# A change to a kernel

A Trainium2 kernel in raw Bass. Each change is traced through the code before it is run; then its result is given, and at the end why.

## The inputs

From the reference program:

~~~python
D_MODEL = 1024
BATCH = 1
SEQ = 1024
DEPTH = 1
D_MIX = D_MODEL
C_CONV = D_MIX // 4
C_POOL = D_MIX // 4
C_ATTN = D_MIX - C_CONV - C_POOL
DIFF_HEADS = 4
DIFF_HEAD_DIM = C_ATTN // (2 * DIFF_HEADS)
CONV_WIDTH = 31
POOL_WINDOWS = (2, 4, 8, 16)
POOL_GROUP = C_POOL // len(POOL_WINDOWS)
N_IN = 2 * C_CONV + C_POOL + 3 * C_ATTN
N_EXPERT_GROUPS = 4
EXPERTS_PER_GROUP = 4
N_EXPERTS = N_EXPERT_GROUPS * EXPERTS_PER_GROUP
D_EXPERT = D_MODEL // 4
MOE_TOP_K = 2
ATTN_BLOCK = 128
NORM_EPS = 1e-6
DEPTH_2 = 2
PLE_DIM = 256
EPS = 1e-6
MLA_HEADS = 4
MLA_Q_RANK = 384
MLA_KV_RANK = 256
MLA_NOPE = 128
MLA_ROPE = 64
MLA_V = 128
MLA_WIDTH = MLA_HEADS * MLA_V
ROPE_THETA = 10000.0
Q_BLOCK = 128
GLA_HEADS = 4
GLA_DK = 64
GLA_DV = 128
GLA_WIDTH = GLA_HEADS * GLA_DV
GLA_GATE_RANK = 16
GLA_TAU = 16.0
GLA_CHUNK = 64
D_MIX_2 = MLA_WIDTH + GLA_WIDTH
D_IN = sum(IN_SPLITS)
_drawn_inputs = setup_inputs
def setup_inputs(seed=0):
    out = dict(first_inputs(seed))
    for name, value in second_inputs(seed + 1).items():
        if name != "x":
            out[name + "_2"] = value
    return out
def setup_inputs(seed=0):
    import zlib
    import numpy as np
    out = dict(_drawn_inputs(seed))
    spreads = {}
    factors = {'conv_b': 3.333,
     'conv_ln_g': 4.686,
     'conv_ln_b': 5.549,
     'conv_pw_b': 3.004,
     'pool_scale': 4.021,
     'q_norm_g': 4.034,
     'k_norm_g': 3.552,
     'attn_sub_norm_g': 2.822,
     'router_g_b': 7.978,
     'router_e_b': 8.0,
     'ln_mix_2': 3.304,
     'mla_q_norm_2': 8.0,
     'mla_kv_norm_2': 8.0,
     'gla_b_gate_fwd_2': 4.463,
     'gla_b_gate_bwd_2': 4.271,
     'gla_out_norm_2': 6.697,
     'ple_norm_2': 8.0,
     'final_norm_2': 2.791}
    for name, (base, spread) in spreads.items():
        noise = np.random.default_rng([zlib.crc32(name.encode()), seed]).standard_normal(out[name].shape)
        drawn = base * np.exp(spread * noise) if base else spread * noise
        out[name] = __import__('jax').numpy.asarray(drawn.astype(out[name].dtype))
    for name, factor in factors.items():
        out[name] = (out[name] * factor).astype(out[name].dtype)
    return out
~~~

## The kernel

This version passes the check below. Parts that the changes do not touch are left out, as marked.

~~~python
from contextlib import ExitStack
import numpy as np
import concourse.bass as bass
from concourse import mybir
F32 = mybir.dt.float32
F32R = mybir.dt.float32r
I32 = mybir.dt.int32
U32 = mybir.dt.uint32
ALU = mybir.AluOpType
ACT = mybir.ActivationFunctionType
AX = mybir.AxisListType
ds = bass.ds
P = 128
S = 1024
D = 1024
NT = S // P
KD = D // P
HALF = 512
# ... lines 19 to 22 left out
DH = 64
# ... lines 24 to 31 left out
LAYERS = 2
C_CQ, C_CKV, C_KR, C_GA, C_GQ, C_GK, C_GV, C_LR, C_GG = 0, 384, 640, 704, 1216, 1472, 1728, 2240, 2272
CH = 64
NCH = S // CH
# ... lines 36 to 39 left out
L_MIX, L_PLE, L_QN, L_KVN, L_GB, L_GO = 0, 8, 16, 19, 21, 25
# ... lines 41 to 64 left out
def settle(eng, semaphore):
    eng.sem_inc(semaphore, 1)
def accumulate(pe, o, pairs):
    last = len(pairs) - 1
    for i, (l, r) in enumerate(pairs):
        mm = pe.matmul(o, l, r, start=(i == 0), stop=(i == last))
    return mm
def accumulate_split(pe, o, parts, before=None):
    last = len(parts) - 1
    for i, (lh, ll, rh, rl) in enumerate(parts):
        if before is not None:
            before(i)
        pe.matmul(o, lh, rh, start=(i == 0), stop=False)
        pe.matmul(o, lh, rl, start=False, stop=False)
        mm = pe.matmul(o, ll, rh, start=False, stop=(i == last))
    return mm
def program(nc, A, out, UPTO=99, dbg=None):
    ctx = ExitStack()
    with ctx:
        def sb(name, shape, dt=F32):
            return ctx.enter_context(nc.sbuf_tensor(name, shape, dt))
        def sem(name):
            return ctx.enter_context(nc.semaphore(name))
        def sems(name, n):
            return [sem(f"{name}{i}") for i in range(n)]
        big = -(-nc.sbuf_base // 32) * 32
        H = sb("H", [P, NT, D])
        HT = sb("HT", [P, KD, S])
        MIX = sb("MIX", [P, KD, S])
# ... lines 94 to 99 stand in the diff
        WTr = nc.alloc_sbuf_tensor_at("WT_lo", [P, 2, KD, HALF], F32R, offset=big + 3 * row + 4 * 4 * KD * P)
        X_at = big + 3 * row + 4 * 4 * KD * P + 4 * 2 * KD * HALF
        WF_at, WT_at = big + 3 * row, big + 3 * row + 4 * 4 * KD * P
        WFr = nc.alloc_sbuf_tensor_at("WF_lo", [P, 4, KD, P], F32R, offset=WF_at)
        wb_hi = nc.alloc_sbuf_tensor_at("WB_hi", [P, 3, KD, P], F32R, offset=X_at)
# ... lines 105 to 111 stand in the diff
        ident = sb("ident", [P, P])
        ones = sb("ones", [P, P])
        vec1 = sb("vec1", [P, NV1])
        vec2 = sb("vec2", [P, LAYERS + 1, NV2])
        vl = sb("vl", [P, NV2])
        kc = sb("kc", [P, NK])
        eps = sb("eps", [P, 1])
        mhalf = sb("mhalf", [P, 8])
# ... lines 120 to 131 stand in the diff
            return ps[:, b, at:at + n]
# ... lines 133 to 138 stand in the diff
        HTf = HT[:, :, :].rearrange("p k t -> p (k t)")
        MXf = MIX[:, :, :].rearrange("p k t -> p (k t)")
        WTf = WT[:, :, :, :].rearrange("p s k n -> p (s k n)")
        WFf = WF[:, :, :, :].rearrange("p s k n -> p (s k n)")
        def slot(flat, i, n=1):
            return flat[:, i * S:(i + n) * S]
        u_pad = Hf[:, 0:2108].rearrange("p (c t) -> p c t", c=2)
        y_cv = Hf[:, 2108:4156].rearrange("p (c t) -> p c t", c=2)
        sq_cv = Hf[:, 0:2048].rearrange("p (c t) -> p c t", c=2)
# ... lines 148 to 152 left out
        r_cv = MXf[:, 0:1024]
# ... lines 154 to 162 left out
        on = xn[:, 0, 0:384].rearrange("p (b q) -> p b q", b=3)
# ... lines 164 to 214 left out
        hg = MXf[:, 4096:6144].rearrange("p (b n) -> p b n", b=2)
        hgT = MXf[:, 6144:8192].rearrange("p (b k n) -> p b k n", b=2, k=KD)
# ... lines 217 to 240 stand in the diff
        rtmp = WFf[0:64, 1280:1792]
        p_tok = slot(WFf, 0, 2).rearrange("p (t c) -> p t c", t=NT)
        wpp = slot(WFf, 2, 2).rearrange("p (c n) -> p c n", c=2)
        pT = slot(X, 4, 2).rearrange("p (c t) -> p c t", c=2)
# ... lines 245 to 251 stand in the diff
        for pair in range(2):
            UNITS += [("gq", pair, C_GQ + pair * P, P), ("gk", pair, C_GK + pair * P, P)]
# ... lines 254 to 257 left out
        NU = len(UNITS)
        UI = {(k, i): u for u, (k, i, _, _) in enumerate(UNITS)}
        W_DMAS = [2 if k == "kl" else 1 for k, _, _, _ in UNITS]
        W_SOFAR = [sum(W_DMAS[v] for v in range(u % 2, u + 1, 2)) for u in range(NU)]
        W_LAYER = [sum(W_DMAS[s::2]) for s in range(2)]
        FILLS = [("p", 0, j) for j in range(8)]
# ... lines 264 to 274 left out
        n_tp, n_ht = sem("n_tp"), sem("n_ht")
        pool_chain, dve_chain, act_chain = sem("pool_chain"), sem("dve_chain"), sem("act_chain")
        b_w, b_ready, b_evac = sems("b_w", 3), sem("b_ready"), sems("b_evac", 2)
        p_ready = sem("p_ready")
        c_w, c_ready, c_evac = sems("c_w", 2), sem("c_ready"), sem("c_evac")
# ... lines 280 to 287 stand in the diff
            sem(n) for n in ("qz_ready", "s_ready", "s_max", "s_neg", "e_ready", "a_ready", "t_ready", "at_evac",
                             "o_ready", "o_cp", "o_n", "ot_ready", "ot_evac", "qz_zero"))
        wo_w, wo_ready, wo_evac = sems("wo_w", 2), sem("wo_ready"), sem("wo_evac")
        xn_st = sems("xn_st", 2)
# ... lines 292 to 297 left out
        m_tab, m_tok, m_dst = sem("m_tab"), sem("m_tok"), sem("m_dst")
        m_xt, m_ht, m_gu, m_sg, m_act, m_at, m_aT, m_dn, m_y = (
            sem(n) for n in ("m_xt", "m_ht", "m_gu", "m_sg", "m_act", "m_at", "m_aT", "m_dn", "m_y"))
        h_in = sem("h_in")
        comb = sem("comb")
# ... lines 303 to 308 stand in the diff
        for h in range(4):
# ... lines 310 to 317 left out
        l_ms, l_r, l_c = sem("l_ms"), sem("l_r"), sem("l_c")
        wh_ready, wl_ready, mx_hi, mx_lo = sem("wh_ready"), sem("wl_ready"), sem("mx_hi"), sem("mx_lo")
        uw, f_ready, f_evac = sems("uw", 2), sem("f_ready"), sems("f_evac", 2)
# ... lines 321 to 327 stand in the diff
            if t < NT:
                act.wait_ge(*ready(t))
                if squares is None:
                    act.wait_ge(n_tp, N * NT + (t + 1))
# ... lines 332 to 340 left out
        def nt_pool(pool, chain, N, scale=False):
# ... lines 342 to 350 left out
        def nt_pe(pe, N, t):
            pe.wait_ge(n_xn, N * NT + (t + 1))
            pe.wait_ge(n_ht, N * NT + (t + 1))
            for c in range(KD):
                tp = pe.transpose(bank(2 + 2 * (t % 2) + c // 4, P, (c % 4) * P), xn[:, t % 2, c * P:(c + 1) * P], ident[:, :])
            tp.then_inc(n_tp, 1)
        def nt_dve(dve, N, t, gain, to=HT):
            dve.wait_ge(n_tp, N * NT + (t + 3))
            for c in range(2):
                g = gain[:, 4 * c:4 * c + 4].unsqueeze(2).to_broadcast([P, 4, P])
                o = dve.tensor_tensor(to[:, 4 * c:4 * c + 4, t * P:(t + 1) * P], quads(2 + 2 * (t % 2) + c), g, ALU.mult)
            o.then_inc(n_ht, 1)
        def ht_ready(N, tiles=NT):
            return N * NT + (2 + tiles)
# ... lines 365 to 426 left out
        def layers(eng, layer):
            if UPTO < 90:
                layer(0)
            else:
                with eng.Fori(0, LAYERS) as L:
# ... lines 432 to 437 stand in the diff
            eng.drain().then_inc(dbgsem, 1)
        def locals_():
# ... lines 440 to 442 left out
        def _(sp):
# ... lines 444 to 543 left out
            def layer(L):
# ... lines 545 to 552 left out
                for u, (kind, i, c0, n) in enumerate(UNITS):
                    if u >= 2:
# ... lines 555 to 560 stand in the diff
                        up_weights(0)
                    if kind == "kl":
                        for to, c, m in ((0, C_KR, 64), (64, C_LR, 32)):
                            sp.dma_start(WF[:, 1 - u % 2, :, to:to + m], win[:, :, c:c + m]).then_inc(u_w[u % 2], 16)
# ... lines 565 to 577 stand in the diff
                    sp.wait_ge(f_ready, L * NF + FI[("p", h - 2, 7)] + 1)
                    up_weights(h)
                sp.wait_ge(f_ready, L * NF + FI[("v", 6, 0)] + 1)
                sp.dma_start(WT[:, 1, :, :], A["w_out_2"][ds(L, 1), :, HALF:D].rearrange("a (k p) c -> p (a k) c", p=P)).then_inc(wo_w[1], 16)
# ... lines 582 to 604 left out
        def _(pool):
# ... lines 606 to 626 left out
            for c in range(2):
# ... lines 628 to 635 left out
                for lo, ww in ((0, wA), (64, wB)):
# ... lines 637 to 641 left out
                    last = pool.tensor_tensor(pp[r, 2 * PADP:W0], ww[r, 2 * PADP:W0], pp[r, 2 * PADP:W0], ALU.subtract)
# ... lines 643 to 736 left out
            def layer(L):
# ... lines 738 to 754 stand in the diff
                pool.memset(HT[64:P, 5, :], 0.0).then_inc(hz_ready, 1)
# ... lines 756 to 764 left out
        def _(act):
# ... lines 766 to 812 left out
            for c in range(2):
                for half in range(2):
                    n = 2 * c + half
# ... lines 816 to 834 stand in the diff
                act.activation(MIX[:, m, half * HALF:(half + 1) * HALF], bank(n), ACT.Identity, bias=vec1[:, V_PB + m:V_PB + m + 1]).then_inc(pw_evac, 1)
# ... lines 836 to 896 left out
            def expert_act(i, o):
# ... lines 898 to 907 left out
                if has(i, o - 1):
                    act.wait_ge(m_dn, t)
                    wait_past(act, m_sc[p], i * 16 + 16 * ((o - 1) // 2))
                    act.activation(yb[:, p, :], psf[:, 6 * HALF:8 * HALF], ACT.Copy).then_inc(m_y, 1)
# ... lines 912 to 914 left out
            for half in range(2):
# ... lines 916 to 926 stand in the diff
                        hs = slice(half * HALF, (half + 1) * HALF)
                        act.wait_ge(u_ready, L * 2 * NU + 2 * u + half + 1)
# ... lines 929 to 946 left out
                        if kind in ("cq", "ckv"):
                            if (kind, i) == ("cq", 0):
                                act.wait_ge(*gla(L, "q", 3))
                            if (kind, i) == ("ckv", 0):
                                act.wait_ge(hz_ready, L * 2 + 1)
                            if (kind, i) == ("ckv", 1):
                                act.wait_ge(*gla(L, "done", 3))
                            to, sq = (c_q, sq_q) if kind == "cq" else (c_kv, sq_kv)
# ... lines 955 to 960 stand in the diff
                        act.wait_ge(*gla(L, "k", h - 1))
                    for half in range(2):
                        hs, bias = slice(half * HALF, (half + 1) * HALF), vl[:, L_GB + h:L_GB + h + 1]
# ... lines 964 to 968 left out
                def exps(h):
# ... lines 970 to 974 left out
                    act.activation(la, la, ACT.Exp, scale=1 / 16.0)
                    act.activation(cum, cum, ACT.Exp, scale=1 / 16.0)
# ... lines 977 to 990 stand in the diff
                    if h >= 1:
# ... lines 992 to 1051 left out
                for g in range(STEPS):
# ... lines 1053 to 1063 left out
                    if 1 <= g <= 4 * NT:
                        q = g - 1
                        G = q // 4
# ... lines 1067 to 1103 left out
                for u in range(2 * NT):
# ... lines 1105 to 1107 left out
                    if 2 <= u < 6:
                        weights_hi(3, 2 * (u - 2))
# ... lines 1110 to 1115 stand in the diff
            if UPTO < 90:
                return finish_debug(act)
        @block.tensor
        def _(pe):
# ... lines 1120 to 1159 left out
            for c in range(2):
                for half in range(2):
# ... lines 1162 to 1176 stand in the diff
            pe.wait_ge(pw_evac, 4)
            for g in range(NB + 5):
# ... lines 1179 to 1294 left out
            for t in range(NT - 1):
                nt_pe(pe, 2, t)
            def layer(L):
# ... lines 1298 to 1320 stand in the diff
                        pe.wait_ge(*gla(L, "kvc", h - 1))
                    for half in range(2):
                        mm = pe.matmul(bank(2 + half), wgs[:, h, :], lrz[:, half * HALF:(half + 1) * HALF], start=True, stop=True)
                    mm.then_inc(g_pe, 1)
                def inner(h):
# ... lines 1326 to 1335 stand in the diff
                    for t in range(NT):
                        tp = pe.transpose(bank(6 + t // 4, P, (t % 4) * P), la[:, t * P:(t + 1) * P], ident[:, :])
                    tp.then_inc(g_pe, 1)
# ... lines 1339 to 1349 stand in the diff
                    for t in range(NT):
                        ts = slice(t * P, (t + 1) * P)
                        mm = accumulate(pe, bank(6 + t // 4, P, (t % 4) * P), [(gv[h % 2][:, ts], Af[:, ts]), (gv[h % 2][:, ts], Ab[:, ts]),
# ... lines 1353 to 1391 left out
                def fill(f):
# ... lines 1393 to 1408 left out
                    else:
                        G = h
# ... lines 1411 to 1457 left out
                for n in range(2):
                    pe.wait_ge(wl_ready, L * 4 * KD + W_1 + (n + 1) * KD)
                    for t in range(NT):
# ... lines 1461 to 1467 stand in the diff
                        if u >= NT + 2 and UPTO > 13:
                            nt_pe(pe, L * 2 + 3, t - 2)
                    if n == 0:
                        pe.wait_ge(p_in, L * 32 + 32)
                        for b in range(4):
                            for t in range(4):
                                tp = pe.transpose(bank(2 + b, P, t * P), p_tok[:, 4 * (b % 2) + t, (b // 2) * P:(b // 2 + 1) * P], ident[:, :])
# ... lines 1475 to 1479 left out
                for n in range(2):
                    pe.wait_ge(wl_ready, L * 4 * KD + W_1 + (n + 3) * KD)
                    for t in range(NT):
# ... lines 1483 to 1489 stand in the diff
                        accumulate(pe, bank(6 + u % 2), [(pT[:, c, t * P:(t + 1) * P], wpp[:, c, n * HALF:(n + 1) * HALF]) for c in range(2)]).then_inc(pg_ready, 1)
# ... lines 1491 to 1498 left out
        def _(dve):
# ... lines 1500 to 1550 left out
            for n in range(2 * NT + 2):
# ... lines 1552 to 1570 left out
                if n >= 2:
# ... lines 1572 to 1574 left out
                    dve.tensor_scalar(to[:, :, (q % NT) * P:(q % NT + 1) * P], quads(2 + q % 2), vec1[:, gc:gc + 1], None, ALU.mult).then_inc(c_tev, 1)
            convolve(TAPS)
# ... lines 1577 to 1593 stand in the diff
            dve.wait_ge(idready, 4)
# ... lines 1595 to 1757 left out
            for t in range(NT):
                dve.wait_ge(x_in[t], 64)
                dve.tensor_tensor(H[:, t, :], H[:, t, :], y_tok[0][t], ALU.add).then_inc(comb, 1)
# ... lines 1761 to 1769 stand in the diff
            dve.wait_ge(iotas, 3)
# ... lines 1771 to 1774 left out
            def layer(L):
                hc = Chain(dve, dve_chain, L * (PER or 0) + base)
# ... lines 1777 to 1783 stand in the diff
                def gate(h):
# ... lines 1785 to 1793 left out
                    dve.tensor_tensor(chunks(gt), cc, refs.unsqueeze(2).to_broadcast([P, NCH, CH]), ALU.subtract)
# ... lines 1795 to 1806 stand in the diff
                    for par, to in ((0, q_even), (1, q_odd)):
                        v = lambda a: a.rearrange("p (t c i) -> p t c i", t=NT, c=2)[:, :, par, :]
                        o = dve.tensor_tensor(v(to), v(cum), v(q), ALU.mult)
# ... lines 1810 to 1815 stand in the diff
                            o = dve.copy_predicated(to[:, b * HALF:(b + 1) * HALF].rearrange("p (t i) -> p t i", t=4),
                                                    mask.bitcast(U32).unsqueeze(1).to_broadcast([P, 4, P]), quads(2 + 2 * d + b))
# ... lines 1818 to 1830 left out
                def finish(h):
# ... lines 1832 to 1834 left out
                    for half in range(2):
                        hs = slice(half * HALF, (half + 1) * HALF)
                        o = dve.tensor_tensor(sqg[:, hs], bank(6 + half), sqg[:, hs], ALU.mult)
                    hc.link(o)
                    dve.scalar_tensor_tensor(out=MIX[:, 4 + h, :], in0=sqg, scalar=vl[:, L_GO:L_GO + 1], in1=MIX[:, 4 + h, :], op0=ALU.mult, op1=ALU.mult).then_inc(g_dve, 1)
                def rotate(to, src, hs, tmp):
                    dve.tensor_tensor(tmp, src[64:P, :], rope[64:P, hs], ALU.mult)
                    hc.link(dve.tensor_tensor(to[0:64, hs], src[0:64, :], rope[0:64, hs], ALU.mult))
# ... lines 1843 to 1849 stand in the diff
                    causal(h)
                    scan_states(h)
# ... lines 1852 to 1862 left out
                def fill(f):
# ... lines 1864 to 1873 left out
                    else:
                        mm = MIX[:, h // 2, (h % 2) * HALF:(h % 2 + 1) * HALF]
                        o = dve.tensor_tensor(mm, bank(f % 2), mm, ALU.mult)
                    o.then_inc(f_evac[f % 2], 1)
                def weights_lo(i, k):
                    n = i % 2
# ... lines 1880 to 1886 stand in the diff
                    fill(f)
                f = 8
                for g in range(STEPS):
# ... lines 1890 to 1904 left out
                    if 1 <= g <= 4 * NT:
                        q = g - 1
                        G = q // 4
# ... lines 1908 to 1910 left out
                        dve.tensor_copy(PT[G % 2][:, 0:4, (q % 4) * P:(q % 4 + 1) * P], quads(6)).then_inc(a_tev[0], 1)
                    if g >= STEPS - KD:
                        weights_lo(0, g - (STEPS - KD))
                if UPTO <= 12:
# ... lines 1915 to 1920 stand in the diff
                        mix_lo(0, u + 2)
# ... lines 1922 to 1940 left out
                for u in range(2 * NT):
# ... lines 1942 to 1947 left out
                    if n == 1:
                        o.then_inc(h_in, 1)
                    if 2 <= u < 6:
# ... lines 1951 to 1965 stand in the diff
def kernel(**inputs):
# ... lines 1967 to 1977 left out
~~~

## The check

Each version is built for the chip and then run in the instruction-level simulator with its race detector on. The run must end, and the outputs must be finite and agree with the reference within bounds. A version can fail by a data race, a semaphore race, a deadlock, NaN or inf, wrong values, a read of memory that it has not written, or a refusal by the build. The simulator fills memory that was never written with NaN and refuses most reads of bytes that still belong to an earlier tile.

## Change 1, to the kernel above

~~~diff
--- before.py
+++ after.py
@@ -94,6 +94,8 @@
         WF = sb("WF", [P, 4, KD, P])
         WT = sb("WT", [P, 2, KD, HALF])
         X = sb("X", [P, 10240])
+        xn = sb("xn", [P, 2, D])
+        assert nc.sbuf_base == big + 4 * (3 * KD * S + 4 * KD * P + 2 * KD * HALF + 10240 + 2 * D)
         row = 4 * KD * S
         HTr = nc.alloc_sbuf_tensor_at("HT_hi", [P, KD, S], F32R, offset=big + row)
         MIXr = nc.alloc_sbuf_tensor_at("MIX_lo", [P, KD, S], F32R, offset=big + 2 * row)
@@ -105,7 +107,8 @@
         wc_hi = [nc.alloc_sbuf_tensor_at("WQ_hi", [P, KD, HALF], F32R, offset=X_at + 4 * 4 * S),
                  nc.alloc_sbuf_tensor_at("WK_hi", [P, KD, HALF], F32R, offset=WF_at), WTr[:, 1, :, :]]
         w_hi = [nc.alloc_sbuf_tensor_at(f"W_hi{i}", [P, KD, HALF], F32R, offset=X_at + 4 * KD * P * i) for i in (0, 6)]
-        assert nc.sbuf_base == X_at + 4 * 10240
+        wu_hi = nc.alloc_sbuf_tensor_at("WU_hi", [P, 2, KD, P], F32R, offset=X_at + 4 * 9 * S)
+        Hr = nc.alloc_sbuf_tensor_at("H_lo", [P, NT, KD, P], F32R, offset=big)
         w1_hi = [nc.alloc_sbuf_tensor_at("W1a_hi", [P, KD, HALF], F32R, offset=X_at), None]
         w1_hi[1] = (nc.alloc_sbuf_tensor_at("W1b_hi", [P, 6, HALF], F32R, offset=WF_at + 4 * KD * P),
                     nc.alloc_sbuf_tensor_at("W1c_hi", [P, 2, HALF], F32R, offset=X_at + 4 * 5 * S))
@@ -120,12 +123,13 @@
         ss = sb("ss", [P, 8])
         rs = sb("rs", [P, 8])
         stat = sb("stat", [P, 64])
-        xn = sb("xn", [P, 2, D])
         rope_w = sb("rope", [P, S + PADP])
         rope = rope_w[:, 0:S]
         shared = sb("shared", [P, 1280])
-        lamt = sb("lamt", [P, 4, DH])
-        pwb = sb("pwb", [P, 2, P])
+        small = sb("small", [P, 512])
+        lamt = small[:, 0:4 * DH].rearrange("p (i d) -> p i d", i=4)
+        pwb = small[:, 256:512].rearrange("p (c n) -> p c n", c=2)
+        marks = sb("marks", [P, 48])
         ps = ctx.enter_context(nc.psum_tensor("ps", [P, 8, HALF], F32))
         psf = ps[:, :, :].rearrange("p b n -> p (b n)")
         def bank(b, n=HALF, at=0):
@@ -133,6 +137,7 @@
         def quads(b):
             return ps[:, b, :].rearrange("p (c n) -> p c n", n=P)
         xn_dram = nc.dram_tensor("xn_dram", (S, D), F32).ap()
+        h_dram = nc.dram_tensor("h_dram", (S, D), F32).ap()
         y_dram = nc.dram_tensor("y_dram", (2 * S, D), F32).ap()
         slot_dram = nc.dram_tensor("slot_dram", (MTILES * P, 4), I32).ap()
         Hf = H[:, :, :].rearrange("p t d -> p (t d)")
@@ -217,24 +222,24 @@
         q_dup = [slot(X, 0), slot(X, 1)]
         k_dup = [slot(X, 2), slot(X, 3)]
         cum, la, gt, q_in, sqg = (slot(X, i) for i in range(4, 9))
-        wgs = X[:, 9 * S:9 * S + 4 * P].rearrange("p (h n) -> p h n", h=4)
-        refs, lasts, decay = (X[:, 9 * S + 512 + 16 * i:9 * S + 528 + 16 * i] for i in range(3))
-        k_in = MIX[:, 1, :]
+        wgs = small[:, :].rearrange("p (h n) -> p h n", h=4)
+        refs, lasts, decay = (marks[:, 16 * i:16 * i + 16] for i in range(3))
+        kf, kb = slot(WTf, 0), slot(WTf, 1)
         q_even, q_odd = slot(WTf, 2), slot(WTf, 3)
         kv = slot(WTf, 4, 2).rearrange("p (c v) -> p c v", c=NCH)
         st = slot(WTf, 6, 2).rearrange("p (c v) -> p c v", c=NCH)
-        ks, Af, Ab = (MIX[:, i, :] for i in (0, 2, 3))
+        ks_even, ks_odd, Af, Ab = (MIX[:, i, :] for i in range(4))
         gv = [slot(WFf, 2), slot(WFf, 3)]
-        lrz = xn[:, 0, :]
+        lrz = xn[:, 1, :]
         reset = shared[:, 0:S]
         mask_f, mask_b = shared[:, S:S + P], shared[:, S + P:S + 2 * P]
-        y_tok = [[slot(MXf, t) for t in range(NT)], [slot(WTf, t) for t in range(NT)]]
+        y_tok = [[slot(X, t) for t in range(NT)], [slot(WTf, t) for t in range(NT)]]
         c_q = [slot(X, i) for i in range(3)]
         c_kv = [slot(X, 3), slot(X, 4)]
         kr = slot(X, 5)
-        sq_q = [slot(X, 6), slot(X, 7), xn[:, 0, :]]
+        sq_q = [slot(X, 6), slot(X, 7), slot(WTf, 0)]
         sq_kv = [xn[:, 1, :], slot(X, 8)]
-        r_q, r_kv = slot(X, 9), slot(X, 6)
+        r_q, r_kv = slot(WTf, 4), slot(X, 6)
         PT = [WTf[:, 4 * S:8 * S].rearrange("p (k q) -> p k q", k=KD), X[:, 6 * S:10 * S].rearrange("p (k q) -> p k q", k=KD)]
         uq = [WFf[:, o:o + 768].rearrange("p (k n) -> p k n", k=3) for o in (2048, 0)]
         ukv = [WFf[:, o + 768:o + 1280].rearrange("p (k n) -> p k n", k=2) for o in (2048, 0)]
@@ -245,7 +250,7 @@
         sgp = slot(WFf, 0).rearrange("p (b n) -> p b n", b=2)
         fgain = rope[:, :]
         krr = slot(X, 8)
-        kr0 = xn[0:64, 1, :]
+        kr0 = xn[64:P, 1, :]
         pos_i = X[:, 7 * S:8 * S].bitcast(I32)
         ang, turns = slot(X, 8), slot(X, 9)
         UNITS = [("kl", 0, C_KR, 96)]
@@ -280,8 +285,8 @@
         c_red, c_rs, c_qn, c_tp, c_tev = (sem(n) for n in ("c_red", "c_rs", "c_qn", "c_tp", "c_tev"))
         cv_dve, pool_d = sem("cv_dve"), sem("pool_d")
         pl_ready, pl_evac = sem("pl_ready"), sem("pl_evac")
-        ln_mu, ln_xc, ln_sq, ln_var, ln_sd, ln_n, ln_ys, pw_ready, pw_evac = (
-            sem(n) for n in ("ln_mu", "ln_xc", "ln_sq", "ln_var", "ln_sd", "ln_n", "ln_ys", "pw_ready", "pw_evac"))
+        ln_pe, ln_dve, ln_act = sem("ln_pe"), sem("ln_dve"), sem("ln_act")
+        pw_ready, pw_evac = sem("pw_ready"), sem("pw_evac")
         lam_e, padded = sem("lam_e"), sem("padded")
         pw_in = sem("pw_in")
         qz_ready, s_ready, s_max, s_neg, e_ready, a_ready, t_ready, at_evac, o_ready, o_cp, o_n, ot_ready, ot_evac, qz_zero = (
@@ -303,6 +308,9 @@
         v2_in, vl_ready, row_in, rope_set = (
             sem(n) for n in ("v2_in", "vl_ready", "row_in", "rope_set"))
         z_ready, lz_ready, hz_ready, wg_in, kr_done = (sem(n) for n in ("z_ready", "lz_ready", "hz_ready", "wg_in", "kr_done"))
+        uh_ready, ul_ready = sem("uh_ready"), sem("ul_ready")
+        v_tp, v_ev = sem("v_tp"), sem("v_ev")
+        h_st, h_back = sems("h_st", 2), sem("h_back")
         u_w, u_ready, u_evac = sems("u_w", 2), sem("u_ready"), sems("u_evac", 2)
         g_pe, g_act, g_dve = sem("g_pe"), sem("g_act"), sem("g_dve")
         GLA_STEPS = {g_pe: [("z", 0)], g_act: [("t", 0), ("e", 0)], g_dve: [("d", 0), ("k", 0), ("q", 0)]}
@@ -321,7 +329,6 @@
         a_s, a_neg, a_e, a_p, a_t, a_tev = sem("a_s"), sem("a_neg"), sem("a_e"), sem("a_p"), sems("a_t", 2), sems("a_tev", 2)
         p_in, p_tp, p_ev, pg_ready, pg_sg, pg_evac = sem("p_in"), sem("p_tp"), sem("p_ev"), sem("pg_ready"), sem("pg_sg"), sem("pg_evac")
         f_out, out_st = sem("f_out"), sem("out_st")
-        dbgsem, dbgdma = sem("dbgsem"), sem("dbgdma")
         settled = sem("settled")
         block = ctx.enter_context(nc.Block())
         def nt_act(act, N, t, ready, stored=None, squares=None, scale=True):
@@ -432,6 +439,8 @@
                     layer(L)
         def unit_evac(L, u, half):
             return L * NU + (u + 2)
+        def mx_at(L, j, t):
+            return L * 3 * NT + (2 * NT + j * NT + t + 1)
         def fill_evac(L, f):
             return L * (NF // 2) + (f // 2 + 2)
         def finish_debug(eng):
@@ -555,6 +564,10 @@
                         sp.wait_ge(u_ready, L * 2 * NU + 2 * (u - 1))
                         settle(sp, settled)
                     if u == 1:
+                        for t in range(NT):
+                            sp.wait_ge(h_in, L * NT + (t + 1))
+                            settle(sp, settled)
+                            sp.dma_start(h_dram[t * P:(t + 1) * P, :], H[:, t, :]).then_inc(h_st[2 * t // NT], 16)
                         sp.wait_ge(h_in, L * NT + NT)
                         settle(sp, settled)
                     if (kind, i) == ("ga", 0):
@@ -565,13 +578,18 @@
                     else:
                         sp.dma_start(WF[:, 1 - u % 2, :, 0:n], win[:, :, c0:c0 + n]).then_inc(u_w[u % 2], 16)
                     if u == 1:
-                        sp.wait_ge(z_ready, L + 1)
+                        sp.wait_ge(z_ready, L * 3 + 1)
                         for r, name in ((0, "gla_w_gate_fwd_2"), (1, "gla_w_gate_bwd_2")):
                             sp.dma_start(wgs[16 * r:16 * r + 16, :, 64 * r:64 * r + 64],
                                          A[name][ds(L, 1)].rearrange("a r (h d) -> r (a h) d", h=4)).then_inc(wg_in, 16)
                 sp.dma_start(WT[:, 0, :, :], A["w_out_2"][ds(L, 1), :, 0:HALF].rearrange("a (k p) c -> p (a k) c", p=P)).then_inc(wo_w[0], 16)
                 sp.wait_ge(u_ready, L * 2 * NU + 2 * NU)
                 up_weights(1)
+                for half in range(2):
+                    sp.wait_ge(h_st[half], L * 64 + 64)
+                settle(sp, settled)
+                for t in range(NT):
+                    sp.dma_start(H[:, t, :], h_dram[t * P:(t + 1) * P, :]).then_inc(h_back, 16)
                 if UPTO <= 11:
                     return
                 for h in (2, 3):
@@ -738,17 +756,33 @@
                 hc = Chain(pool, pool_chain, L * 2 * NT + base)
                 pool.wait_ge(h_in, L * NT + NT)
                 pool.tensor_copy(vl[:, :], vec2[:, ds(L, 1), :].rearrange("p a n -> p (a n)")).then_inc(vl_ready, 1)
+                def unit_lo(u):
+                    w, n = 1 - u % 2, UNITS[u][3]
+                    pool.wait_ge(uh_ready, L * NU + (u + 1))
+                    settle(pool, settled)
+                    pool.tensor_tensor(WFr[:, w, :, 0:n], WF[:, w, :, 0:n], wu_hi[:, w, :, 0:n].bitcast(F32), ALU.subtract).then_inc(ul_ready, 1)
+                unit_lo(0)
                 pool.memset(wgs, 0.0)
-                pool.memset(WT[:, 0, :, :], 0.0)
-                pool.memset(MIX[:, 0:4, :], 0.0).then_inc(z_ready, 1)
+                pool.memset(WT[:, 0, :, :], 0.0).then_inc(z_ready, 1)
                 pool.wait_ge(n_tp, L * 2 * NT + (3 * NT + 2))
                 settle(pool, settled)
-                pool.memset(lrz, 0.0).then_inc(lz_ready, 1)
+                pool.memset(lrz[0:64, :], 0.0).then_inc(lz_ready, 1)
+                unit_lo(1)
+                pool.wait_ge(mx_lo, mx_at(L, 0, NT - 1))
+                settle(pool, settled)
+                pool.memset(MIX[:, 0:4, :], 0.0).then_inc(z_ready, 1)
+                for u in range(2, 16):
+                    unit_lo(u)
                 pool.wait_ge(kr_done, L + 1)
                 pool.wait_ge(*gla(L, "kt", 3))
+                pool.wait_ge(ul_ready, L * NU + 16)
                 settle(pool, settled)
-                pool.memset(kr[64:P, :], 0.0)
+                pool.memset(kr[64:P, :], 0.0).then_inc(z_ready, 1)
+                pool.wait_ge(z_ready, L * 3 + 3)
+                settle(pool, settled)
                 pool.tensor_copy(kr[0:64, :], kr0).then_inc(hz_ready, 1)
+                for u in range(16, NU):
+                    unit_lo(u)
                 pool.wait_ge(u_ready, L * 2 * NU + 2 * NU)
                 settle(pool, settled)
                 pool.memset(HT[64:P, 1, :], 0.0)
@@ -816,19 +850,19 @@
                     act.wait_ge(pl_ready, n + 1)
                     act.activation(MIX[:, 2 + c, half * HALF:(half + 1) * HALF], bank(n), ACT.Copy, scale=vec1[:, V_PS + c:V_PS + c + 1]).then_inc(pl_evac, 1)
             for half in range(2):
-                act.wait_ge(ln_xc, half + 1)
+                act.wait_ge(ln_dve, half + 1)
                 for c in range(2):
                     sq = act.activation(sq_cv[:, c, half * HALF:(half + 1) * HALF], y_cv[:, c, half * HALF:(half + 1) * HALF], ACT.Square)
-                sq.then_inc(ln_sq, 1)
+                sq.then_inc(ln_act, 1)
             for half in range(2):
-                act.wait_ge(ln_var, half + 1)
-                act.activation(r_cv[:, half * HALF:(half + 1) * HALF], bank(6 + half), ACT.Sqrt, scale=1.0 / 256, bias=eps[:, 0:1]).then_inc(ln_sd, 1)
+                act.wait_ge(ln_pe, half + 3)
+                act.activation(r_cv[:, half * HALF:(half + 1) * HALF], bank(6 + half), ACT.Sqrt, scale=1.0 / 256, bias=eps[:, 0:1]).then_inc(ln_act, 1)
             for half in range(2):
-                act.wait_ge(ln_n, half + 1)
+                act.wait_ge(ln_dve, half + 3)
                 for c in range(2):
                     yy = y_cv[:, c, half * HALF:(half + 1) * HALF]
                     si = act.activation(yy, yy, ACT.Silu, scale=vec1[:, V_LG + c:V_LG + c + 1], bias=vec1[:, V_LB + c:V_LB + c + 1])
-                si.then_inc(ln_ys, 1)
+                si.then_inc(ln_act, 1)
             for n in range(4):
                 half, m = n // 2, n % 2
                 act.wait_ge(pw_ready, n + 1)
@@ -916,11 +950,27 @@
                 act.sem_inc(u_evac[half], 1)
                 act.sem_inc(f_evac[half], 1)
             PER = 4 * 2 + 4 + 2
+            def rows_hi(act, L, t):
+                act.wait_ge(n_ht, ht_ready(L * 2 + 2, t + 1))
+                ts = slice(t * P, (t + 1) * P)
+                act.activation(HTr[:, :, ts], MIX[:, :, ts], ACT.Copy).then_inc(mx_hi, 1)
             for t in range(NT + 1):
                 nt_act(act, 2, t, lambda t: (h_in, t + 1), squares=psf[:, 6 * HALF:8 * HALF])
+                if 4 <= t < NT:
+                    rows_hi(act, 0, t - 4)
             def layer(L):
                 hc = Chain(act, act_chain, L * PER)
+                def unit_hi(u):
+                    w, n = 1 - u % 2, UNITS[u][3]
+                    act.wait_ge(u_w[u % 2], L * 16 * W_LAYER[u % 2] + 16 * W_SOFAR[u])
+                    act.activation(wu_hi[:, w, :, 0:n], WF[:, w, :, 0:n], ACT.Copy).then_inc(uh_ready, 1)
                 act.wait_ge(vl_ready, L + 1)
+                act.wait_ge(n_tp, L * 2 * NT + (3 * NT + 1))
+                unit_hi(0)
+                for t in range(4, NT - 1):
+                    rows_hi(act, L, t)
+                unit_hi(1)
+                rows_hi(act, L, NT - 1)
                 def evac(kind, i):
                     u = UI[(kind, i)]
                     for half in range(2):
@@ -955,6 +1005,12 @@
                             act.activation(to[i][:, hs], bank(half), ACT.Copy)
                             o = act.activation(sq[i][:, hs], bank(half), ACT.Square)
                         o.then_inc(u_evac[half], 1)
+                        if 1 <= u < NU - 1 and half == 0:
+                            unit_hi(u + 1)
+                    if kind == "gv":
+                        for half in range(2):
+                            act.wait_ge(v_tp, L * 8 + (2 * i + half + 1))
+                            act.activation(gv[i % 2][:, half * HALF:(half + 1) * HALF], bank(half), ACT.Copy).then_inc(v_ev, 1)
                 def gate(h):
                     act.wait_ge(*gla(L, "z", h))
                     if h >= 1:
@@ -977,14 +1033,15 @@
                     act.activation(decay, lasts, ACT.Exp, scale=1 / 16.0).then_inc(g_act, 1)
                 def ks_copy(h):
                     act.wait_ge(*gla(L, "kt", h))
-                    act.wait_ge(z_ready, L + 1)
+                    act.wait_ge(z_ready, L * 3 + 2)
                     for half in range(2):
-                        o = act.activation(ks[:, half * HALF:(half + 1) * HALF], bank(6 + half), ACT.Copy)
+                        act.activation(ks_even[0:64, half * HALF:(half + 1) * HALF], ps[0:64, 6 + half, :], ACT.Copy)
+                        o = act.activation(ks_odd[64:P, half * HALF:(half + 1) * HALF], ps[64:P, 6 + half, :], ACT.Copy)
                     o.then_inc(g_act, 1)
                 def kv_copy(h):
                     act.wait_ge(*gla(L, "kv", h))
                     for b in range(4):
-                        o = act.activation(kv[:, 8 * (b % 2):8 * (b % 2) + 8, :].rearrange("p (c two) v -> p two c v", two=2)[:, b // 2, :, :], quads(2 + b), ACT.Copy)
+                        o = act.activation(kv[:, 4 * b:4 * b + 4, :], quads(2 + b), ACT.Copy)
                     o.then_inc(g_act, 1)
                 def square(h):
                     act.wait_ge(*gla(L, "o", h))
@@ -1110,6 +1167,8 @@
                         weights_hi(3, 2 * (u - 2) + 1)
                     if u >= NT + 1:
                         nt_act(act, L * 2 + 4, u - NT - 1, lambda t: (h_in, L * NT + (NT + t + 1)))
+                    if u >= NT + 4:
+                        rows_hi(act, L + 1, u - NT - 4)
                 for t in (NT - 1, NT):
                     nt_act(act, L * 2 + 4, t, lambda t: (h_in, L * NT + (NT + t + 1)))
             layers(act, layer)
@@ -1162,15 +1221,15 @@
                     pe.matmul(bank(2 * c + half), pwb[:, c, :], p_pad[:, c, PADP + half * HALF:PADP + (half + 1) * HALF], start=True, stop=True).then_inc(pl_ready, 1)
             pe.wait_ge(cv_dve, 1)
             for half in range(2):
-                accumulate(pe, bank(4 + half), [(ones[:, :], y_cv[:, c, half * HALF:(half + 1) * HALF]) for c in range(2)]).then_inc(ln_mu, 1)
+                accumulate(pe, bank(4 + half), [(ones[:, :], y_cv[:, c, half * HALF:(half + 1) * HALF]) for c in range(2)]).then_inc(ln_pe, 1)
             for half in range(2):
-                pe.wait_ge(ln_sq, half + 1)
-                accumulate(pe, bank(6 + half), [(ones[:, :], sq_cv[:, c, half * HALF:(half + 1) * HALF]) for c in range(2)]).then_inc(ln_var, 1)
+                pe.wait_ge(ln_act, half + 1)
+                accumulate(pe, bank(6 + half), [(ones[:, :], sq_cv[:, c, half * HALF:(half + 1) * HALF]) for c in range(2)]).then_inc(ln_pe, 1)
             pe.wait_ge(pl_evac, 4)
             pe.wait_ge(pw_in, 80)
             for n in range(4):
                 half, m = n // 2, n % 2
-                pe.wait_ge(ln_ys, half + 1)
+                pe.wait_ge(ln_act, half + 5)
                 accumulate(pe, bank(n), [(cpw[:, c, m * P:(m + 1) * P], y_cv[:, c, half * HALF:(half + 1) * HALF]) for c in range(2)]).then_inc(pw_ready, 1)
             if UPTO <= 4:
                 return finish_debug(pe)
@@ -1298,23 +1357,32 @@
                 def unit(kind, i):
                     u = UI[(kind, i)]
                     s = u % 2
-                    pe.wait_ge(u_w[s], L * 16 * W_LAYER[s] + 16 * W_SOFAR[u])
+                    w = 1 - s
+                    if u == 0:
+                        nt_pe(pe, L * 2 + 2, NT - 1)
+                    pe.wait_ge(ul_ready, L * NU + (u + 1))
                     for half in range(2):
-                        if u == 0 and half == 1:
-                            nt_pe(pe, L * 2 + 2, NT - 1)
                         if u == 0:
-                            pe.wait_ge(n_ht, ht_ready(L * 2 + 2, (half + 1) * NT // 2))
+                            pe.wait_ge(mx_lo, mx_at(L, 0, (half + 1) * NT // 2 - 1))
                         pe.wait_ge(u_evac[half], L * NU + u + 1)
-                        if kind == "gv":
+                        if u >= 1 and UNITS[u - 1][0] == "gv":
+                            pe.wait_ge(v_ev, L * 8 + (2 * UNITS[u - 1][1] + half + 1))
+                        m, hs = UNITS[u][3], slice(half * HALF, (half + 1) * HALF)
+                        mm = accumulate_split(pe, ps[0:m, half, :].rearrange("p (t n) -> p t n", t=4),
+                                                  [(wu_hi[:, w, k, 0:m], WFr[:, w, k, 0:m], HTr[:, k, hs].rearrange("p (t n) -> p t n", t=4), Hr[:, 4 * half:4 * half + 4, k, :])
+                                                   for k in range(KD)])
+                        mm.then_inc(u_ready, 1)
+                    if kind == "gv":
+                        for half in range(2):
+                            pe.wait_ge(u_evac[half], unit_evac(L, u, half))
                             for t in range(4):
-                                mm = accumulate(pe, bank(half, P, t * P), [(HT[:, k, (4 * half + t) * P:(4 * half + t + 1) * P], WF[:, 1 - s, k, :]) for k in range(KD)])
-                        else:
-                            m = UNITS[u][3]
-                            mm = accumulate(pe, ps[0:m, half, :], [(WF[:, 1 - s, k, 0:m], HT[:, k, half * HALF:(half + 1) * HALF]) for k in range(KD)])
-                        mm.then_inc(u_ready, 1)
+                                at = (4 * half + t) * P
+                                tp = pe.transpose(bank(half, P, t * P), gv[i % 2][:, at:at + P], ident[:, :])
+                            tp.then_inc(v_tp, 1)
                 def gates(h):
                     if h == 0:
                         pe.wait_ge(wg_in, L * 32 + 32)
+                        pe.wait_ge(kr_done, L + 1)
                         for half in range(2):
                             pe.wait_ge(u_evac[half], unit_evac(L, 0, half))
                     else:
@@ -1326,10 +1394,9 @@
                     pe.wait_ge(*gla(L, "k", h))
                     if h >= 1:
                         pe.wait_ge(*gla(L, "r", h - 1))
-                    for d in range(2):
+                    for d, kk in enumerate((kf, kb)):
                         for t in range(NT):
-                            r = slice(64 * d, 64 * d + 64)
-                            mm = pe.matmul(bank(2 + 2 * d + t // 4, P, (t % 4) * P), k_in[r, t * P:(t + 1) * P], q_in[r, t * P:(t + 1) * P], start=True, stop=True)
+                            mm = pe.matmul(bank(2 + 2 * d + t // 4, P, (t % 4) * P), kk[:, t * P:(t + 1) * P], q_in[:, t * P:(t + 1) * P], start=True, stop=True)
                     mm.then_inc(g_pe, 1)
                     if h >= 1:
                         pe.wait_ge(*gla(L, "done", h - 1))
@@ -1339,11 +1406,10 @@
                 def states(h):
                     pe.wait_ge(*gla(L, "ks", h))
                     pe.wait_ge(*gla(L, "am", h))
-                    for half in range(2):
-                        pe.wait_ge(u_evac[half], unit_evac(L, UI[("gv", h)], half))
-                    for c in [*range(0, NCH, 2), *range(1, NCH, 2)]:
-                        r, ts = slice(CH * (c % 2), CH * (c % 2) + CH), slice(c // 2 * P, (c // 2 + 1) * P)
-                        mm = pe.matmul(bank(2 + 2 * (c % 2) + c // 8, P, (c // 2 % 4) * P), ks[r, ts], gv[h % 2][r, ts], start=True, stop=True)
+                    pe.wait_ge(v_ev, L * 8 + 2 * h + 2)
+                    for c in range(NCH):
+                        t = c // 2
+                        mm = pe.matmul(bank(2 + c // 4, P, (c % 4) * P), (ks_even, ks_odd)[c % 2][:, t * P:(t + 1) * P], gv[h % 2][:, t * P:(t + 1) * P], start=True, stop=True)
                     mm.then_inc(g_pe, 1)
                 def outputs(h):
                     pe.wait_ge(*gla(L, "st", h))
@@ -1461,7 +1527,7 @@
                         u, ts = n * NT + t, slice(t * P, (t + 1) * P)
                         pe.wait_ge(wo_evac, L * 2 * NT + (2 * NT + u - 1))
                         if n == 0:
-                            pe.wait_ge(mx_lo, L * 2 * NT + 2 * NT + (t + 1))
+                            pe.wait_ge(mx_lo, mx_at(L, 1, t))
                         accumulate_split(pe, bank(u % 2), [(HTr[:, k, ts], MIXr[:, k, ts], w_hi[n][:, k, :], WTr[:, n, k, :]) for k in range(KD)]).then_inc(wo_ready, 1)
                         if u == NT + 2 and UPTO > 13:
                             pe.wait_ge(p_ev, L * 4 + 4)
@@ -1483,7 +1549,7 @@
                         u, ts = n * NT + t, slice(t * P, (t + 1) * P)
                         pe.wait_ge(pg_evac, L * 2 * NT + u + 1)
                         if n == 0:
-                            pe.wait_ge(mx_lo, L * 2 * NT + 2 * NT + (NT + t + 1))
+                            pe.wait_ge(mx_lo, mx_at(L, 2, t))
                         accumulate_split(pe, bank(u % 2), [(HTr[:, k, ts], MIXr[:, k, ts], w_hi[n][:, k, :], WTr[:, n, k, :]) for k in range(KD)])
                         if u == 0:
                             nt_pe(pe, L * 2 + 3, NT - 1)
@@ -1577,17 +1643,17 @@
             dve.drain().then_inc(cv_dve, 1)
             for half in range(2):
                 hs = slice(half * HALF, (half + 1) * HALF)
-                dve.wait_ge(ln_mu, half + 1)
+                dve.wait_ge(ln_pe, half + 1)
                 for c in range(2):
                     xc = dve.scalar_tensor_tensor(out=y_cv[:, c, hs], in0=bank(4 + half), scalar=-1.0 / 256, in1=y_cv[:, c, hs], op0=ALU.mult, op1=ALU.add)
-                xc.then_inc(ln_xc, 1)
+                xc.then_inc(ln_dve, 1)
             for half in range(2):
                 hs = slice(half * HALF, (half + 1) * HALF)
-                dve.wait_ge(ln_sd, half + 1)
+                dve.wait_ge(ln_act, half + 3)
                 chain.link(dve.reciprocal(r_cv[:, hs], r_cv[:, hs]))
                 for c in range(2):
                     yn = dve.tensor_tensor(y_cv[:, c, hs], y_cv[:, c, hs], r_cv[:, hs], ALU.mult)
-                yn.then_inc(ln_n, 1)
+                yn.then_inc(ln_dve, 1)
             if UPTO <= 4:
                 return finish_debug(dve)
             dve.wait_ge(c_ready, 3 * NT)
@@ -1761,9 +1827,9 @@
                 dve.wait_ge(comb, t + 1)
                 dve.tensor_tensor(H[:, t, :], H[:, t, :], y_tok[1][t], ALU.add).then_inc(h_in, 1)
                 if UPTO > 10 and t >= 2:
-                    nt_dve(dve, 2, t - 2, vec2[:, 0, L_MIX:L_MIX + 8])
+                    nt_dve(dve, 2, t - 2, vec2[:, 0, L_MIX:L_MIX + 8], MIX)
             if UPTO > 10:
-                nt_dve(dve, 2, NT - 2, vec2[:, 0, L_MIX:L_MIX + 8])
+                nt_dve(dve, 2, NT - 2, vec2[:, 0, L_MIX:L_MIX + 8], MIX)
             if UPTO <= 10:
                 return finish_debug(dve)
             dve.sem_inc(pg_evac, 2)
@@ -1777,7 +1843,17 @@
                 next_gain = vec2[:, ds(L + 1, 1), L_MIX:L_MIX + 8].rearrange("p a n -> p (a n)")
                 dve.wait_ge(vl_ready, L + 1)
                 settle(dve, settled)
-                nt_dve(dve, L * 2 + 2, NT - 1, vl[:, L_MIX:L_MIX + 8])
+                def rows_lo(t):
+                    if t % 4 == 0:
+                        dve.wait_ge(h_st[t // 4], L * 64 + 64)
+                    dve.wait_ge(mx_hi, mx_at(L, 0, t))
+                    ts = slice(t * P, (t + 1) * P)
+                    dve.tensor_tensor(Hr[:, t, :, :], MIX[:, :, ts], HTr[:, :, ts].bitcast(F32), ALU.subtract).then_inc(mx_lo, 1)
+                for t in range(4):
+                    rows_lo(t)
+                nt_dve(dve, L * 2 + 2, NT - 1, vl[:, L_MIX:L_MIX + 8], MIX)
+                for t in range(4, NT):
+                    rows_lo(t)
                 dirs = ((slice(0, 64), 1), (slice(64, P), -1))
                 def chunks(a):
                     return a.rearrange("p (c i) -> p c i", c=NCH)
@@ -1795,12 +1871,13 @@
                     dve.tensor_tensor(chunks(la), lasts.unsqueeze(2).to_broadcast([P, NCH, CH]), cc, ALU.subtract).then_inc(g_dve, 1)
                 def products(h):
                     dve.wait_ge(*gla(L, "e", h))
-                    dve.wait_ge(z_ready, L + 1)
+                    dve.wait_ge(z_ready, L * 3 + 1)
                     for half in range(2):
                         dve.wait_ge(u_evac[half], unit_evac(L, UI[("gk", h // 2)], half))
                     q, k = q_dup[h % 2], k_dup[h % 2]
                     dve.tensor_tensor(q_in, q_in, q, ALU.mult)
-                    dve.tensor_tensor(k_in, gt, k, ALU.mult)
+                    dve.tensor_tensor(kf[0:64, :], gt[0:64, :], k[0:64, :], ALU.mult)
+                    dve.tensor_tensor(kb[64:P, :], gt[64:P, :], k[64:P, :], ALU.mult)
                     dve.tensor_tensor(la, la, k, ALU.mult).then_inc(g_dve, 1)
                     if h >= 1:
                         dve.wait_ge(*gla(L, "o", h - 1))
@@ -1810,6 +1887,7 @@
                     o.then_inc(g_dve, 1)
                 def causal(h):
                     dve.wait_ge(*gla(L, "a", h))
+                    dve.wait_ge(z_ready, L * 3 + 2)
                     settle(dve, settled)
                     for d, (to, mask) in enumerate(((Af, mask_f), (Ab, mask_b))):
                         for b in range(2):
@@ -1843,7 +1921,7 @@
                     return dve.tensor_tensor(to[0:64, hs], to[0:64, hs], tmp, ALU.add)
                 for half in range(2):
                     dve.wait_ge(u_evac[half], unit_evac(L, 0, half))
-                rotate(kr0, krr, slice(0, S), q_in[0:64, :]).then_inc(kr_done, 1)
+                rotate(kr0, krr, slice(0, S), q_in[64:P, :]).then_inc(kr_done, 1)
                 gate(0)
                 products(0)
                 for h in range(4):
@@ -1880,7 +1958,7 @@
                     dve.wait_ge(wh_ready, L * 4 * KD + W_1 + (i * KD + k + 1))
                     dve.tensor_tensor(WTr[:, n, k, :], WT[:, n, k, :], w_hi[n][:, k, :].bitcast(F32), ALU.subtract).then_inc(wl_ready, 1)
                 def mix_lo(j, t):
-                    dve.wait_ge(mx_hi, L * 2 * NT + 2 * NT + (j * NT + t + 1))
+                    dve.wait_ge(mx_hi, mx_at(L, 1 + j, t))
                     ts = slice(t * P, (t + 1) * P)
                     dve.tensor_tensor(MIXr[:, :, ts], MIX[:, :, ts], HTr[:, :, ts].bitcast(F32), ALU.subtract).then_inc(mx_lo, 1)
                 for f in range(8):
@@ -1915,6 +1993,7 @@
                     return
                 for t in range(2):
                     mix_lo(0, t)
+                dve.wait_ge(h_back, L * 128 + 128)
                 for u in range(2 * NT):
                     n, t = u // NT, u % NT
                     if u + 2 < NT:
@@ -1951,15 +2030,16 @@
                         weights_lo(3, 2 * (u - 2))
                         weights_lo(3, 2 * (u - 2) + 1)
                     if u >= NT + 3:
-                        nt_dve(dve, L * 2 + 4, u - NT - 3, next_gain)
+                        nt_dve(dve, L * 2 + 4, u - NT - 3, next_gain, MIX)
                 for t in (NT - 3, NT - 2):
-                    nt_dve(dve, L * 2 + 4, t, next_gain)
+                    nt_dve(dve, L * 2 + 4, t, next_gain, MIX)
                 assert PER is None or hc.n == PER, (hc.n, PER)
             layers(dve, layer)
             if UPTO < 90:
                 return finish_debug(dve)
             dve.wait_ge(row_in, 32)
             dve.wait_ge(n_ht, ht_ready(2 * LAYERS + 2, NT - 1))
+            dve.wait_ge(mx_hi, mx_at(LAYERS, 0, 3))
             for t in range(NT):
                 dve.wait_ge(n_rs, (2 * LAYERS + 2) * NT + t + 1)
                 dve.scalar_tensor_tensor(out=HT[:, t, :], in0=H[:, t, :], scalar=rs[:, t:t + 1], in1=fgain, op0=ALU.mult, op1=ALU.mult).then_inc(f_out, 1)
~~~

### Trace

1. Hunks in order.
- Allocation: `xn` moves after `X`; new F32R aliases `wu_hi` (X_at + 36864 B) and `Hr` (over `H`); `small` holds `lamt`, `pwb`, `wgs`; `marks`, `h_dram` are new.
- Views: `kf`, `kb`, `ks_even`, `ks_odd`; `lrz` to `xn[:, 1]`; `y_tok[0]` to X; `sq_q[2]`, `r_q` to WT; `kr0` to `xn[64:P, 1]`.
- Semaphores: seven `ln_*` fold into three; `uh_ready`, `ul_ready`, `v_tp`, `v_ev`, `h_st`, `h_back` added; `dbgsem`, `dbgdma` removed; `mx_at` counts 3·NT a layer.
- SP: spills H at u == 1, reloads it after the units.
- Pool: `unit_lo`, three `z_ready` increments, half memset of `lrz`.
- ACT: `rows_hi`, `unit_hi`, gv re-evacuation, split `ks_copy`.
- PE: `accumulate_split` units, gv transposes, full-K `inner` and `states`.
- DVE: `nt_dve` into MIX, `rows_lo`, `kf`/`kb`, `rotate` with `kr0` and `q_in[64:P]`, three other new waits.

2. Layout. The assert sums H, HT, MIX, WF, WT, X and `xn`, matching the allocation order. `wu_hi` is 2·8·128 = 2048 floats from X float 9216. So `wu_hi[:, 0]` is X slot 9 and `wu_hi[:, 1]` is `xn[:, 0]`. `small` at 512 floats equals the old `lamt` plus `pwb`; growth is `marks`, 192 B. `dbgsem` is named in `finish_debug`, which the printed calls reach only for UPTO below 90.

3. Do the partitions of `rotate` fit the new `kr0`? The body is:
`dve.tensor_tensor(tmp, src[64:P, :], rope[64:P, hs], ALU.mult)`,
`dve.tensor_tensor(to[0:64, hs], src[0:64, :], rope[0:64, hs], ALU.mult)`,
`dve.tensor_tensor(to[0:64, hs], to[0:64, hs], tmp, ALU.add)`.
With `to = kr0 = xn[64:P, 1, :]`, `to[0:64]` is partitions 64–127. `tmp = q_in[64:P, :]` also starts at 64. Input starts: 64/64, 0/0, 64/64. The Trainium skill, "VectorE: DVE Perf Modes", says the back end compares the start partitions of the SBUF inputs and refuses a mismatch; all three pairs match. `pool.tensor_copy(kr[0:64, :], kr0)` now reads 64–127 and writes 0–63 on GpSimd; the Trainium skill does not say whether that shift is refused, so it remains a build risk.

4. Who writes `lrz` before the gate matmul? The reader is `pe.matmul(bank(2 + half), wgs[:, h, :], lrz[:, half * HALF:...])`, all 128 partitions of `xn[:, 1]`. Rows 0–63: `pool.memset(lrz[0:64, :], 0.0)`, after `n_tp >= 3*NT+2` = 26, the last transpose of `xn` slot 1 (t = 7). Rows 64–127: `rotate` into `kr0`, and `pe.wait_ge(kr_done, L + 1)` orders the read. `wgs` is zeroed and rows 0–31 filled by DMA, so rows 64–127 multiply finite values by zero. The kl evacuation into `lrz` rows 0–31 is in lines left out. `sq_kv[0]` reuses `xn[:, 1]` only after `hz_ready >= L*2+1`, the Pool copy out of `kr0`.

5. `mx_hi`/`mx_lo` counts. `mx_at(0,0,t)` = 17+t, so 16 precede. The prologue adds `rows_hi` t = 0..3 (17–20); the layer adds t = 4..7 (21–24), matching `rows_lo` waits 17–24. j = 1, 2 give 25–40. The tail runs u = 12..15, `rows_hi(act, L+1, 0..3)`, 41–44 = `mx_at(1,0,0..3)`. Per layer 4+16+4 = 24. The final wait `mx_at(2,0,3)` = 48+20 = 68 = 20 + 2·24, reached exactly. It keeps the last HT writes behind ACT's `HTr` writes.

6. Start-of-layer waits, L = 0. ACT: `n_tp >= 25`, then `unit_hi(0)` (w = 1) overwrites `xn[:, 0]`. Transpose t waits in `nt_dve` at N·8+t+3, so t = 6 (slot 0) gives 25; the slot is free. `rows_hi(7)` needs `n_ht >= 26`, from DVE `nt_dve(..., NT-1)`. That needs `n_tp >= 26` from PE `nt_pe`, first in unit 0, and `rows_lo(0..3)`, which need `h_st[0] >= 64`. SP issues the stores at u == 1 behind `h_in` waits only, four of 16 per semaphore. No cycle. `unit_hi(1)` needs `u_w[1]`, issued after `h_in >= 8`.

7. `Hr` against H. `rows_lo(t)` overwrites `H[:, t]` after `h_st` confirms the store. For t ≤ 6, ACT's norm read of H precedes `rows_hi(t)` through `n_ht`; for t = 7 likewise. The reload waits `u_ready >= 2*NU` per layer and both `h_st`, so PE reads of `Hr` are finished. DVE waits `h_back >= L*128+128`, the full 8·16.

8. `unit_hi(u+1)` into `wu_hi[:, w']`: is unit u−1, the last reader of that slot, finished? It follows `act.wait_ge(u_ready, ... 2u+1)`, so unit u half 0 has completed. The Trainium skill, "PSUM — Partial Sum Buffer", states matmuls complete in program order, so unit u−1 is done. `unit_lo(u)` waits `uh_ready`, then rewrites WF slot w in place; PE waits `ul_ready`. SP's refill for u+2 waits `u_ready >= 2(u+1)`, after PE read the slot. For kl, n = 96, both DMAs cover columns 0–95.

9. Pool order. After `unit_lo(15)` Pool waits `kt,3`, then runs `unit_lo(16..)`. A deadlock arises if PE issues unit 16 before `inner(3)`. The unit list and PE order are left out.

10. `z_ready`. Three Pool increments a layer: WT memset (1), MIX memset (2), `kr` memset (3). The MIX memset waits `mx_lo >= mx_at(L,0,7)`, after all `rows_lo` reads and, through `mx_hi`, all `rows_hi` reads. `ks_copy` and `causal` wait for 2. `products` waits for 1 and writes WT slots 0–3 and X, no longer MIX. The zero halves of `kf`, `kb`, `ks_even`, `ks_odd` come from these memsets, so K = 128 sums equal the old K = 64 ones.

11. `states`/`kv_copy`. Chunk c goes to bank 2 + c//4, column (c%4)·128; copy b writes `kv[:, 4b:4b+4]`. c = 0→bank 2, c = 7→bank 3 col 384, c = 15→bank 5; consistent.

12. gv path. PE computes [feature, token], ACT evacuates into `gv`, PE waits `u_evac >= L*NU+u+2` and transposes into bank `half`. ACT half 0 rewrites `gv[:, 0:512]` after `v_tp` 2i+1 while PE reads `gv[:, 512:1024]` into bank 1: disjoint bytes and banks. The next unit waits `v_ev`. `states` waits `L*8+2h+2`. The first evacuation branch is left out.

13. Folded `ln_*`. Each has one incrementing engine: `ln_pe` 1–2 mean, 3–4 variance; `ln_act` 1–2, 3–4, 5–6; `ln_dve` 1–2, 3–4. Waits +3, +3, +5, +3 match.

14. `y_tok[0]` moves to X so `nt_dve` can write MIX during the combine. The loads into X and their ordering after MoE use are left out. In the layer tail, `nt_dve` tile t into MIX and `rows_hi` tile t into HT at u ≥ 11 meet PE's second-pass reads of tile t at u' = 8+t. DVE's step at u−3 precedes in its stream, and its wait on `pg_sg`/`pg_ready` is left out.

15. Weighing. No printed line shows a certain fault; counts in steps 5, 7, 10 and 13 close exactly. Open risks are the GpSimd partition shift, Pool's order at unit 16, and WT slots 0 and 4 as `sq_q[2]`, `r_q`. The riskiest new access is `rows_lo` overwriting H, closed by `dve.wait_ge(h_st[t // 4], L * 64 + 64)`. The forecast is a pass, with a data race or build refusal next most likely.

Verdict before the run: it passes the check (chance of passing: 57 in 100).

### Result

The version failed with a data race.

~~~text
RaceCondition: Serialization hazard (Pool instruction with Q7 core 0 reading SBUF partitions 64-79 then Pool instruction with Q7 core 4 reading SBUF partitions 64-79): the earlier instruction is Pool instruction #408 and engine Pool is only synchronized with Pool instructions through #407 when the current instruction issues; two Q7 cores both reading, or both writing, the same 16 SBUF partitions at the same time can corrupt data and hang the Pool engine (seen on trn2 hardware). Make the Pool engine wait for the earlier instruction's completion before it issues the current one.
Earlier instruction:
I-1841 :  PL TensorCopy out=[dt.float32@X_set+5120:[[10240, 64], [1, 1024]]] in=[dt.float32@xn_set+132096:[[2048, 64], [1, 1024]]]  update:S[hz_ready]++1
Current instruction:
I-1846 :  PL TensorTensor out=[dt.float32r@WF_lo_52_set+1024:[[4096, 128], [1, 1024]]] in=[dt.float32@WF_set+1024:[[4096, 128], [1, 1024]], dt.float32@WU_hi_58_set+1024:[[2048, 128], [1, 1024]]] op=AluOpType.subtract  update:S[ul_ready]++1
~~~

## Trying a fix

The message names two reads of SBUF partitions 64-79 by different Q7 cores. Instruction #408 is `pool.tensor_copy(kr[0:64, :], kr0)`, which increments `hz_ready`. The change moved `kr0` to `xn[64:P, 1, :]`; cores are counted from the operand's start partition, so core 0 reads 64-79. The current instruction is the subtraction of `unit_lo(16)`: w = 1 gives the offsets +1024, and its operands start at partition 0, so core 4 reads 64-79. Its `uh_ready` wait covers ACT's copy but not #408, and the earlier waits reach Pool only through #407. The repair must order #408's completion before the loop. `hz_ready` stands at `L * 2` before the copy and `L * 2 + 1` after. Waiting there keeps the new place of `kr0`. The final `u_ready` wait already covers the last `unit_lo` before the `HT` memsets, through PE's `ul_ready` wait.

~~~diff
--- before.py
+++ after.py
@@ -782,4 +782,5 @@
                 settle(pool, settled)
                 pool.tensor_copy(kr[0:64, :], kr0).then_inc(hz_ready, 1)
+                pool.wait_ge(hz_ready, L * 2 + 1)
                 for u in range(16, NU):
                     unit_lo(u)
~~~

The wait counts the increment attached to the copy itself, so both its reads and writes are complete before `unit_lo(16)` issues. The copy needs nothing from later Pool work, so no cycle arises, and the next `hz_ready` increment is issued later by Pool. What remains is a fault hidden until now: the reuse of WT slots 0 and 4 by `sq_q[2]` and `r_q` beside the weight loads rests partly on left-out lines. A pass is more likely than not. Chance of passing: 77 in 100.

The patched version passed the check.

The patched version passed, which confirms the missing wait for the copy and shows no second fault in the simulator; it was not run on a chip. The patch cures the fault: the read of `kr0` is finished before `unit_lo(16)` issues. It gives up the overlap of the copy with that subtraction and keeps every part of the change. No other printed place needs mending.

## Why change 1 failed

The rule that decides the case comes from the message: two Q7 cores must not both read, or both write, the same 16 SBUF partitions at once. Program order does not prevent it, since the Trainium skill, "GPSIMD Engine Reference", says that consecutive Pool instructions are no barrier between the cores.

Before the change the copy read `xn[0:64, 1, :]` and wrote `kr[0:64, :]`, so each core stayed on its own partitions, and no `unit_lo` followed it.

The message reports corruption and hangs on trn2; a chip was not run.

The trace in hindsight. Step 3 found the shifted copy but asked only about legality: "it remains a build risk". The build accepted it. Step 9 passed the same place, "Pool waits `kt,3`, then runs `unit_lo(16..)`", skipped the copy and tested only for deadlock. Neither asked whether Pool program order was enough. Step 10 counted the third `z_ready` increment without asking why Pool waits on itself, `pool.wait_ge(z_ready, L * 3 + 3)`, just before the copy. That guard had no counterpart on `hz_ready` after it, which was visible in the printed hunk.

Step 15's "No printed line shows a certain fault" was false, and the access it named riskiest, `rows_lo` overwriting H, was not the one that failed. Step 14 misstates a bound: `rows_hi` in the tail starts at u = 12, `nt_dve` at 11. The counts in steps 5, 7 and 13 hold. The other open risks, Pool's order at unit 16 and the WT slots, stand unchanged in the patched version, which passed.

To carry over. The cores are counted from each operand's start partition, so when a change moves the start partition of a Pool operand, check the Pool instructions on both sides of it, even where input and output move together. If the later of two reads partitions that the earlier one reads, or writes partitions that it writes, with a different core, even in a different tensor, the earlier one's completion must be ordered before the later one issues, by a wait on its semaphore, by a wait from which its completion already follows, or by an explicit drain.
